# A change to a kernel

A Trainium2 kernel in raw Bass. Each change is traced through the code before it is run; then its result is given, and at the end why.

## The inputs

From the reference program:

~~~python
D_MODEL = 1024
BATCH = 1
SEQ = 256
DEPTH = 2
HEAD_DIM = 64
ROPE_THETA = 10000.0
NORM_EPS = 1e-6
GMLP_GROUPS = 4
GMLP_WIDTH = GMLP_GROUPS * HEAD_DIM
GMLP_CHUNK = 128
DIL_CONFIGS = ((128, 1), (512, 4), (2048, 16))
DIL_HEADS_PER_GROUP = 4
DIL_HEADS = DIL_HEADS_PER_GROUP * len(DIL_CONFIGS)
DIL_WIDTH = DIL_HEADS * HEAD_DIM
DIL_OUT_WIDTH = DIL_HEADS_PER_GROUP * HEAD_DIM
EVEN_IN = 2 * GMLP_WIDTH + 3 * DIL_WIDTH
EVEN_OUT = GMLP_WIDTH + DIL_OUT_WIDTH
MOBA_HEADS = 12
MOBA_WIDTH = MOBA_HEADS * HEAD_DIM
MOBA_BLOCK = 256
MOBA_TOPK = 3
MOBA_Q_CHUNK = 16
CONV_WIDTH = 256
CONV_TAPS = 3
ODD_IN = 3 * MOBA_WIDTH + 3 * CONV_WIDTH
ODD_OUT = MOBA_WIDTH + CONV_WIDTH
D_FF = 2816
N_EXPERTS = 8
TOP_K = 2
D_FF_EXPERT = 3584
N_EVEN = (DEPTH + 1) // 2
N_ODD = DEPTH // 2
kernel_name = "hybrid_gmlp_dilated_moba_shortconv_moe"
_drawn_inputs = setup_inputs
def setup_inputs(seed: int = 0) -> dict:
    key = jax.random.key(seed)
    ks = jax.random.split(key, 22)
    def nrm(k, shape, scale):
        return jax.random.normal(k, shape, jnp.float32) * scale
    def gain(k, shape):
        return 1.0 + 0.02 * jax.random.normal(k, shape, jnp.float32)
    ne, no = N_EVEN, N_ODD
    return {
        'x': nrm(ks[0], (BATCH, SEQ, D_MODEL), 1.0),
        'norm_mix': gain(ks[1], (DEPTH, D_MODEL)),
        'norm_ffn': gain(ks[2], (DEPTH, D_MODEL)),
        'w_in_ab': nrm(ks[3], (ne, D_MODEL, EVEN_IN), D_MODEL ** -0.5),
        'gmlp_v_gain': gain(ks[4], (ne, GMLP_WIDTH)),
        'gmlp_ws': nrm(ks[5], (ne, GMLP_GROUPS, GMLP_CHUNK, GMLP_CHUNK), GMLP_CHUNK ** -0.5),
        'gmlp_bs': 1.0 + 0.1 * jax.random.normal(ks[6], (ne, GMLP_GROUPS, GMLP_CHUNK), jnp.float32),
        'dil_q_gain': gain(ks[7], (ne, HEAD_DIM)),
        'dil_k_gain': gain(ks[8], (ne, HEAD_DIM)),
        'w_out_ab': nrm(ks[9], (ne, EVEN_OUT, D_MODEL), EVEN_OUT ** -0.5),
        'ffn_w_gate': nrm(ks[10], (ne, D_MODEL, D_FF), D_MODEL ** -0.5),
        'ffn_w_up': nrm(ks[11], (ne, D_MODEL, D_FF), D_MODEL ** -0.5),
        'ffn_w_down': nrm(ks[12], (ne, D_FF, D_MODEL), D_FF ** -0.5),
        'w_in_cd': nrm(ks[13], (no, D_MODEL, ODD_IN), D_MODEL ** -0.5),
        'moba_q_gain': gain(ks[14], (no, HEAD_DIM)),
        'moba_k_gain': gain(ks[15], (no, HEAD_DIM)),
        'conv_w': nrm(ks[16], (no, CONV_TAPS, CONV_WIDTH), CONV_TAPS ** -0.5),
        'w_out_cd': nrm(ks[17], (no, ODD_OUT, D_MODEL), ODD_OUT ** -0.5),
        'router_w': nrm(ks[18], (no, D_MODEL, N_EXPERTS), D_MODEL ** -0.5),
        'moe_w_gate': nrm(ks[19], (no, N_EXPERTS, D_MODEL, D_FF_EXPERT), D_MODEL ** -0.5),
        'moe_w_up': nrm(ks[20], (no, N_EXPERTS, D_MODEL, D_FF_EXPERT), D_MODEL ** -0.5),
        'moe_w_down': nrm(ks[21], (no, N_EXPERTS, D_FF_EXPERT, D_MODEL), D_FF_EXPERT ** -0.5),
    }
def setup_inputs(seed=0):
    import zlib
    import numpy as np
    out = dict(_drawn_inputs(seed))
    spreads = {}
    factors = {'gmlp_v_gain': 3.596,
     'dil_q_gain': 3.278,
     'dil_k_gain': 4.932,
     'moba_q_gain': 8.0,
     'moba_k_gain': 8.0}
    for name, (base, spread) in spreads.items():
        noise = np.random.default_rng([zlib.crc32(name.encode()), seed]).standard_normal(out[name].shape)
        drawn = base * np.exp(spread * noise) if base else spread * noise
        out[name] = __import__('jax').numpy.asarray(drawn.astype(out[name].dtype))
    for name, factor in factors.items():
        out[name] = (out[name] * factor).astype(out[name].dtype)
    return out
~~~

## The kernel

This version passes the check below. Parts that the changes do not touch are left out, as marked.

~~~python
from contextlib import ExitStack
import numpy as np
import concourse.bass as bass
from concourse import mybir
F32 = mybir.dt.float32
F32R = mybir.dt.float32r
BF16 = mybir.dt.bfloat16
I32 = mybir.dt.int32
ACT = mybir.ActivationFunctionType
ALU = mybir.AluOpType
AX = mybir.AxisListType
P = 128
SEQ, D = 256, 1024
TT = SEQ // P
KD = D // P
HD = 64
HH = HD // 2
GW = 256
GG = 4
HEADS = 12
QW = HEADS * HD
# ... lines 22 to 27 left out
NEG = -1e30
# ... lines 29 to 31 left out
SPLITS = 4
# ... lines 33 to 39 left out
C_ID, C_IOTA, C_UP, C_ONE = 0, 128, 256, 384
# ... lines 41 to 45 left out
M_DIL0, M_DIL1, M_CAUSAL = 0, 384, 1152
M_COLS = M_CAUSAL + 256
R_MIX, R_FFN, R_BS, R_CONV = 0, 16, 32, 36
R_ROWS = R_CONV + 6
B_DQ, B_DK, B_MQ, B_MK, B_GV = 0, 64, 128, 192, 256
def constant_tables():
# ... lines 52 to 70 left out
    for t, base in ((0, M_DIL0), (1, M_DIL1)):
        keys = P * (t + 1)
# ... lines 73 to 91 left out
    first = {"in_ab": 0}
# ... lines 93 to 116 left out
    for row in (0, 4 * P):
# ... lines 118 to 120 left out
def decoder_trunk(nc, x, norm_mix, norm_ffn, w_in_ab, gmlp_v_gain, gmlp_ws, gmlp_bs, dil_q_gain, dil_k_gain,
                  w_out_ab, ffn_w_gate, ffn_w_up, ffn_w_down, w_in_cd, moba_q_gain, moba_k_gain, conv_w,
                  w_out_cd, router_w, moe_w_gate, moe_w_up, moe_w_down, const_f32, const_mask, out):
    tiles, units, first, widths = weight_stream(w_in_ab[0], w_out_ab[0], ffn_w_gate[0], ffn_w_up[0],
                                                ffn_w_down[0], w_in_cd[0], w_out_cd[0])
# ... lines 126 to 130 left out
    with ExitStack() as ctx:
        base = (nc.sbuf_base + 31) // 32 * 32
        place = [base]
        def at(name, shape, dt, offset):
            return nc.alloc_sbuf_tensor_at(name, [P, *shape], dt, offset=offset)
        def keep(name, shape, dt=F32):
# ... lines 137 to 145 left out
        colpar = keep("col_params", [48])
        router = keep("router", [KD, NE])
        small = keep("small", [352])
# ... lines 149 to 152 left out
        msk = keep("masks", [M_COLS], BF16)
# ... lines 154 to 158 left out
        act_hi = at("act_hi", [KD, SEQ], F32R, R0)
        act_lo = at("act_lo", [KD, SEQ], F32R, R0 + 8192)
        R1 = R0 + 16384
# ... lines 162 to 167 left out
        pqk = at("p_qk", [TT, 2 * QW], F32, R1)
        pv = at("p_v", [TT, QW], F32, R1 + 12288)
        uv = at("p_uv", [TT, 2 * GW], F32, R1 + 18432)
        tmp = at("rope_tmp", [2, QW // 2], F32, R1 + 22528)
        squares = at("head_squares", [TT, QW // 2], F32, R1 + 18432)
# ... lines 173 to 179 stand in the diff
        c_kT = at("c_kT", [6, SEQ], F32, base + C_SLOT * TILE * 4 + 6144)
        c_probs = [at("c_probs0", [512], F32, R1), at("c_probs1", [512], F32, R1 + 2048),
                   at("c_probs2", [512], F32, base + C_SLOT * TILE * 4 + 12288),
                   at("c_probs3", [512], F32, base + C_SLOT * TILE * 4 + 14336)]
        c_probs_t = at("c_probs_T", [2, 512], F32, R1 + 4096)
        c_rope = at("c_rope", [2, QW // 2], F32, R1 + 18432)
        c_oT = at("c_oT", [6, SEQ], F32, R1 + 18432)
        conv_z = at("conv_z", [2, SEQ], F32, R1 + 10240)
# ... lines 188 to 213 left out
        ps = ctx.enter_context(nc.psum_tensor("psum", [P, 8, 512], F32))
        ident = cst[:, C_ID:C_ID + P]
        def sem(name):
            return ctx.enter_context(nc.semaphore(name))
# ... lines 218 to 223 left out
        hi_ready, lo_ready, unit_used = sem("hi_ready"), sem("lo_ready"), sem("unit_used")
# ... lines 225 to 237 left out
        proj_act = sem("proj_act")
# ... lines 239 to 247 left out
        last_ms, last_std, last_rstd = sem("last_ms"), sem("last_std"), sem("last_rstd")
        rows_cleared = sem("rows_cleared")
# ... lines 250 to 255 stand in the diff
        sum_done, res_added = sem("sum_done"), sem("residual_added")
        fsg_ready, fh_ready, fh_hi_ready, fh_lo_ready = (
            sem("ffn_silu_ready"), sem("ffn_h_ready"), sem("ffn_h_hi"), sem("ffn_h_lo"))
        cv_copied, cv_z, cv_ready = sem("conv_copied"), sem("conv_z_ready"), sem("conv_ready")
# ... lines 260 to 274 left out
        SS, MS, SD, RS = 0, 2, 4, 6
        HSS, HMS, HSD, HRS, HN = 16, 72, 128, 184, 56
        MX, NM, LS, RL = 240, 264, 288, 312
# ... lines 278 to 283 left out
        T_GTOK, T_GSLOT, T_SROW = 512, 516, 517
# ... lines 285 to 304 left out
        def split_lo(dve, u):
            if u >= U_MOE:
                return
            w = units[u][4]
            dve.wait_ge(hi_ready, u + 1)
            dve.tensor_tensor(part(wl, u, w), raw_unit(u), part(wh, u, w).bitcast(F32),
                              ALU.subtract).then_inc(lo_ready, 1)
# ... lines 312 to 329 left out
        heads_of = [(n // 4, [g * 4 + n % 4 for g in range(3)]) for n in range(8)]
        C_ITEMS = ([(0, h, 3) for h in (0, 1, 6, 7)] + [(1, h, 2) for h in (0, 1, 4, 5, 8, 9)])
        C_N = len(C_ITEMS)
        C_PAIRS = C_N // 2
        C_FILL = ((2, 2), (1, 1), (1, 1), (1, 1), (1, 1))
        CONV_BANK, C_O_BANK = (0, 1, 1), (2, 3, 2, 3, 4)
        C_O0 = 8
# ... lines 337 to 339 left out
        def c_scores(n, seg):
            keys = c_keys(n)
# ... lines 342 to 345 left out
        def c_rope_part(eng, link, scratch, which, t, h0, n, roped, rooted=True):
# ... lines 347 to 354 left out
            for a, b in ((0, HH), (HH, 0)):
                ins = eng.tensor_tensor(t2[:, :, a:a + HH], v[:, :, b:b + HH],
                                        sin[:, a:a + HH].unsqueeze(1).broadcast_to([P, n, HH]), ALU.mult)
            link(ins)
            if not rooted:
                ins = eng.tensor_tensor(v, t1, t2, ALU.add)
            else:
                link(eng.tensor_tensor(t1, t1, t2, ALU.add))
                rs = head_sums(HRS, which, t)[:, h0:h0 + n]
                ins = eng.tensor_tensor(v, t1, rs.unsqueeze(2).broadcast_to([P, n, HD]), ALU.mult)
            if roped is None:
                link(ins)
# ... lines 367 to 373 stand in the diff
            return flat[:, 0:4 * keys].rearrange("p (s k) -> p s k", k=keys)[:, 0:3, :]
        col_tiles = ((0, 1, 2, "g", 3, 4), (0, 1, 2, 3, 4))
# ... lines 376 to 469 left out
        def _(pool):
# ... lines 471 to 479 left out
            def rope_tables(gq, gk):
                for n, g in enumerate((gq, gk)):
                    gain = rowpar[:, g:g + HD]
                    for half in range(2):
                        lo = half * HH
# ... lines 485 to 499 left out
            for t in range(TT):
                rs = small[:, HRS + t * GG:HRS + (t + 1) * GG]
                step(pool.tensor_tensor(v[:, t], v[:, t], rs.unsqueeze(2).broadcast_to([P, GG, HD]), ALU.mult))
            pool.tensor_tensor(uv[:, :, GW:2 * GW], uv[:, :, GW:2 * GW],
                               rowpar[:, B_GV:B_GV + GW].unsqueeze(1).broadcast_to([P, TT, GW]),
                               ALU.mult).then_inc(gv_ready, 1)
# ... lines 506 to 511 stand in the diff
                v = c_probs[m][:, 0:ns * keys].rearrange("p (s k) -> p s k", s=ns)
                pool.wait_ge(c_recip, m + 1)
                pool.tensor_tensor(v, v, small[:, RL + 3 * m:RL + 3 * m + ns].unsqueeze(2).broadcast_to([P, ns, keys]),
                                   ALU.mult).then_inc(c_p_scaled_pool, 1)
            pool.wait_ge(cv_z, 1)
# ... lines 517 to 520 left out
            for back in (1, 2):
                for c in range(2):
                    step(pool.tensor_scalar(conv_s[:, 0:SEQ - back], conv_z[:, c, 0:SEQ - back],
                                            taps[2 - back][:, c:c + 1], None, ALU.mult))
                    step(pool.tensor_tensor(conv_y[:, c, back:SEQ], conv_y[:, c, back:SEQ],
# ... lines 526 to 533 stand in the diff
            pool.memset(rt[:, T_JG:T_JG + TT * JCOLS], 0.0).then_inc(zeroed, 1)
            pool.tensor_copy(count_t[:, :, :],
# ... lines 536 to 542 left out
            def add_rows():
                pool.indirect_dma_start(
                    out=sums[:, :], out_offset=bass.IndirectOffsetOnAxis(ap=home_row[:, 0:1], axis=0),
                    in_=y[:, :], in_offset=None, bounds_check=SEQ + P - 1, oob_is_err=True,
                    compute_op=ALU.add).then_inc(rows_summed, 16)
# ... lines 548 to 573 left out
        def _(pe):
# ... lines 575 to 652 left out
            def heads_T(i0, i1):
                for i in range(i0, i1):
                    which, b0 = heads_order[i]
# ... lines 656 to 661 left out
                    if i == 4:
                        pe.wait_ge(proj_act, 5)
                    for bb in range(2):
                        for t in range(TT):
                            blk = 2 * b0 + bb
# ... lines 667 to 670 left out
            def gmlp():
                pe.wait_ge(gv_ready, 1)
                pe.wait_ge(wsT_ready, 1)
                for t in range(TT):
                    for g in range(GG):
                        c = (t * GG + g) * HD
                        mm = pe.matmul(ps[:, 6, c:c + HD], ws_t[:, g, :], uv[:, t, GW + g * HD:GW + (g + 1) * HD],
                                       start=True, stop=True)
# ... lines 679 to 733 stand in the diff
                ab_unit(2, (1,))
                x_T(1, 0, 0)
                ab_unit(3, (1,))
                x_T(1, 0, 1)
            def c_heads_q():
                pe.wait_ge(q_roped, 2)
                pe.wait_ge(row_scale_ready, 2)
                for i in range(3):
                    for bb in range(2):
                        for t in range(TT):
                            blk = 2 * i + bb
# ... lines 745 to 760 left out
            def c_scores_pair(p):
# ... lines 762 to 768 left out
                for seg in range(ns):
                    for n in (2 * p, 2 * p + 1):
                        h = C_ITEMS[n][1] + 2 * seg
                        lo = (h % 2) * HD
                        mm = pe.matmul(c_scores(n, seg), c_qT[lo:lo + HD, h // 2, tt * P:(tt + 1) * P],
                                       c_kT[lo:lo + HD, h // 2, 0:P * (tt + 1)], start=True, stop=True)
                        if seg == ns - 1:
                            mm.then_inc(s_done, 1)
            def c_turn(n):
# ... lines 778 to 782 left out
                if n >= 2:
                    pe.wait_ge(pT_ready, C_O0 + n - 1)
                for b in range(ns * (tt + 1)):
                    mm = pe.transpose(ps[:, 6 + n % 2, b * P:(b + 1) * P], c_probs[n % 4][:, b * P:(b + 1) * P], ident)
                mm.then_inc(pT_done, 1)
            def c_output_pair(p):
                tt, _, ns = C_ITEMS[2 * p]
                pe.wait_ge(pT_ready, C_O0 + 2 * p + 2)
                if p == 0:
# ... lines 792 to 798 stand in the diff
                        for half in range(2):
                            h = C_ITEMS[2 * p + half][1] + 2 * seg
                            mm = pe.matmul(ps[half * HD:(half + 1) * HD, C_O_BANK[p], seg * P:(seg + 1) * P],
                                           pv[:, kb, h * HD:(h + 1) * HD], c_probs_t[:, half, b * P:(b + 1) * P],
                                           start=kb == 0, stop=kb == tt)
                mm.then_inc(o_done, 1)
            def conv_half(n):
# ... lines 806 to 808 left out
                if half == 0:
                    pe.wait_ge(lo_ready, u + 1)
                    if i == 0:
                        pe.wait_ge(proj_act, 11)
# ... lines 813 to 820 left out
            def c_attention():
# ... lines 822 to 840 left out
                    c_turn(2 * p + 1)
# ... lines 842 to 864 stand in the diff
                        cs = slice(half * 512, half * 512 + 512)
                        sl = slice(tt * P, tt * P + P)
                        mm = three(bank(2 * tt + half), act_hi[:, n, sl], act_lo[:, n, sl],
                                   wh[:, u % SPLITS, cs], wl[:, u % SPLITS, cs], n == 0, n == 3)
                    if n == 3 and tt == 0:
                        mm.then_inc(sum_done, 1)
                if tts[-1] == 1:
                    mm.then_inc(unit_used, 1)
            def out_first(tt):
# ... lines 874 to 882 stand in the diff
                    if tt == 0 and half == 1:
                        pe.wait_ge(cv_copied, 2)
# ... lines 885 to 888 left out
                if tt == 1:
                    mm.then_inc(unit_used, 1)
            def out_units(n0, n1):
                for n in range(n0, n1):
# ... lines 893 to 899 stand in the diff
                            sl = slice(tt * P, tt * P + P)
                            mm = three(bank(2 * tt + half), act_hi[:, n, sl], act_lo[:, n, sl],
                                       wh[:, u % SPLITS, cs], wl[:, u % SPLITS, cs], False, False)
                    mm.then_inc(unit_used, 1)
            def out_last():
                for tt in range(TT):
                    for n in range(4, 8):
                        u = first["out_cd"] + n
                        k = n
# ... lines 909 to 915 stand in the diff
                            mm = three(bank(2 * tt + half), act_hi[:, k, sl], act_lo[:, k, sl],
                                       wh[:, u % SPLITS, cs], wl[:, u % SPLITS, cs], False, n == 7)
                        if tt == 1:
                            mm.then_inc(unit_used, 1)
# ... lines 920 to 1143 left out
        def _(act):
# ... lines 1145 to 1273 left out
            def heads_T():
                act.wait_ge(unit_used, first["out_ab"])
                for i in (0, 3, 4):
                    which, b0 = heads_order[i]
# ... lines 1278 to 1282 left out
            def project_cd(u0, u1):
                u, c = u0, 0
                while u < u1:
# ... lines 1286 to 1297 left out
                    for which, r in squares_after[1].get(m, ()):
                        act.wait_ge(proj_act, read_act[1][c])
# ... lines 1300 to 1305 left out
                    if m == 2:
                        act.wait_ge(head_ms, 3)
                        act.activation(small[:, HSD + 8:HSD + HN], small[:, HMS + 8:HMS + HN],
                                       ACT.Sqrt).then_inc(head_std, 1)
# ... lines 1310 to 1335 stand in the diff
                    act.wait_ge(qkT_done, 6 + i + 1)
                    act.activation(c_qT[:, 2 * i:2 * i + 2, :], ps[:, 4 + i, :].rearrange("p (b f) -> p b f", b=2),
                                   ACT.Copy).then_inc(qkT_act, 1)
            def c_heads_k(t):
                act.wait_ge(qkT_done, 9 + 2 * t + 1)
                act.activation(c_kT[:, 0:4, t * P:(t + 1) * P], ps[:, k_banks[t][0], :].rearrange("p (b f) -> p b f", b=4),
                               ACT.Copy).then_inc(qkT_act, 1)
                act.wait_ge(qkT_done, 9 + 2 * t + 2)
                act.activation(c_kT[:, 4:6, t * P:(t + 1) * P], ps[:, k_banks[t][1], 0:2 * P].rearrange("p (b f) -> p b f", b=2),
                               ACT.Copy).then_inc(qkT_act, 1)
            def c_exp(n):
                tt, h0, ns = C_ITEMS[n]
                keys = c_keys(n)
                act.wait_ge(max_ready, C_O0 + n + 1)
                for seg in range(ns):
                    v = c_probs[n % 4][:, seg * keys:(seg + 1) * keys]
                    c = 3 * (n % 8) + seg
                    ins = act.activation(v, v, ACT.Exp, bias=small[:, NM + c:NM + c + 1], scale=q_rstd(n)[:, seg:seg + 1],
                                         accum_out=small[:, LS + c:LS + c + 1])
                ins.then_inc(p_ready, 1)
            def c_turned(n):
# ... lines 1357 to 1363 stand in the diff
                c_heads_q()
                split_hi(act, U_V4 + SPLITS)
                c_heads_k(0)
                act.wait_ge(unit_used, first["conv"])
                for tt in range(TT):
                    ins = act.activation(pv[:, tt, 512:QW], ps[:, tt, 0:QW - 512], ACT.Copy, scale=small[:, RS + tt:RS + tt + 1])
                ins.then_inc(proj_act, 1)
# ... lines 1371 to 1375 left out
                for p in range(C_PAIRS):
# ... lines 1377 to 1381 left out
                    if p == C_PAIRS - 1:
                        c_cat_T(0)
                    c_turned(2 * p)
                    c_turned(2 * p + 1)
# ... lines 1386 to 1397 stand in the diff
                for t in range(TT):
                    act.activation(fh0[:, t, :], bank(t), ACT.Silu, scale=small[:, RS + t:RS + t + 1]).then_inc(silu0_ready, 1)
# ... lines 1400 to 1444 left out
            def square(t):
                act.wait_ge(res_added, 8 + 2 * t + 2)
                act.activation(xs[:, t, :], xres[:, t, :], ACT.Square,
                               accum_out=small[:, SS + t:SS + t + 1]).then_inc(square_done, 1)
# ... lines 1449 to 1467 left out
            def first_gathered():
                for k in range(KD):
# ... lines 1470 to 1472 left out
                    ins = act.activation(xg_hi[:, k, :], ps[:, PAIR_BANKS[k // 2], (k % 2) * P:(k % 2 + 1) * P], ACT.Copy,
                                         scale=colpar[:, g:g + 1])
                    if k % 2 == 1:
                        ins.then_inc((first_pair_hi, xg_hi_ready)[k // 2 % 2], 1)
            def gathered(j1):
                for k in range(KD):
# ... lines 1479 to 1481 left out
                    ins = act.activation(xg_hi[:, k, :], ps[:, 1 if k < 4 else 3, (k % 4) * P:(k % 4 + 1) * P], ACT.Copy,
                                         scale=colpar[:, g:g + 1])
# ... lines 1484 to 1493 left out
            for t in range(TT):
                ins = act.activation(rt[:, T_EXP + t:T_EXP + t + 1], rt[:, T_DIFF + t:T_DIFF + t + 1], ACT.Exp,
                                     scale=small[:, RS + t:RS + t + 1])
# ... lines 1497 to 1528 left out
            for half in range(2):
                if half == 1:
                    act.wait_ge(unit_used, later * JOB_UNITS + (U_MOE + JOB_UNITS))
                act.activation(y_hi[:, half * 512:(half + 1) * 512], bank(6 + half), ACT.Copy,
                               scale=rt[:, T_GSLOT:T_GSLOT + 1]).then_inc(last_hi, 1)
        @block.vector
        def _(dve):
            chain = [0]
            def link(ins):
                chain[0] += 1
                ins.then_inc(dve_chain, 1)
                dve.wait_ge(dve_chain, chain[0])
            def x_lo(n, t, half):
                dve.wait_ge(xt_hi, 4 * n + 2 * t + half + 1)
                for kk in range(4):
                    k = 4 * half + kk
                    g = gain_rows[n] + k
                    ins = dve.scalar_tensor_tensor(
# ... lines 1547 to 1700 left out
            def heads_T():
                dve.wait_ge(unit_used, first["out_ab"])
                for i in (1, 2, 5):
                    which, b0 = heads_order[i]
                    dve.wait_ge(qkT_done, i + 1)
# ... lines 1706 to 1750 stand in the diff
                c = 3 * (n % 8)
                m0 = M_CAUSAL + P - tt * P
                dve.wait_ge(s_done, C_O0 + n + 1)
                if n >= 4:
                    dve.wait_ge(pT_done, C_O0 + n - 3)
# ... lines 1756 to 1760 left out
                dve.scalar_tensor_tensor(out=small[:, NM + c:NM + c + ns], in0=small[:, MX + c:MX + c + ns], scalar=-1.0,
                                         in1=q_rstd(n), op0=ALU.mult, op1=ALU.mult).then_inc(max_ready, 1)
            def c_scale(n):
                tt, h0, ns = C_ITEMS[n]
                keys = c_keys(n)
                c = 3 * (n % 8)
                dve.wait_ge(p_ready, C_O0 + n + 1)
                if n < 4:
                    dve.reciprocal(small[:, RL + c:RL + c + ns], small[:, LS + c:LS + c + ns]).then_inc(c_recip, 1)
                    return
                link(dve.reciprocal(small[:, RL + c:RL + c + ns], small[:, LS + c:LS + c + ns]))
                v = c_probs[n % 4][:, 0:ns * keys].rearrange("p (s k) -> p s k", s=ns)
                dve.tensor_tensor(v, v, small[:, RL + c:RL + c + ns].unsqueeze(2).broadcast_to([P, ns, keys]),
                                  ALU.mult).then_inc(c_p_scaled, 1)
            def c_copy(p):
# ... lines 1776 to 1786 stand in the diff
                dve.wait_ge(unit_used, first["conv"] + 2 * z + 2)
                dve.tensor_tensor(dst[:, :, :], ps[:, CONV_BANK[z], :].rearrange("p (c f) -> p c f", c=2),
                                  scale.unsqueeze(1).broadcast_to([P, 2, SEQ]), ALU.mult).then_inc(cv_copied, 1)
            def c_attention():
# ... lines 1791 to 1796 left out
                for p in range(C_PAIRS):
# ... lines 1798 to 1800 left out
                    if p == 0:
                        split_lo(dve, first["conv"] + 3)
                    else:
                        c_copy(p - 1)
                    if p == 0:
# ... lines 1806 to 1821 stand in the diff
                split_lo(dve, first["conv"] + 5 + SPLITS)
# ... lines 1823 to 1835 stand in the diff
                else:
                    dve.wait_ge(unit_used, (U_FFN, U_IN)[n])
                for half in range(2):
                    v = xres[:, t, half * 512:(half + 1) * 512]
                    if n == 0:
                        ins = dve.tensor_tensor(v, v, bank(2 * t + half), ALU.add)
                    else:
                        ins = dve.scalar_tensor_tensor(out=v, in0=bank(4 + 2 * t + half), scalar=small[:, RS + t:RS + t + 1],
                                                       in1=v, op0=ALU.mult, op1=ALU.add)
                    ins.then_inc(res_added, 1)
            def ffn():
                for u in range(U_FFN + 8, U_FFN + 11):
                    split_lo(dve, u)
                dve.wait_ge(unit_used, U_FFN + 8)
# ... lines 1850 to 1980 left out
            def gathered(j1):
                for k in range(KD):
# ... lines 1983 to 1985 left out
                    ins = dve.scalar_tensor_tensor(
# ... lines 1987 to 1990 left out
            def first_gathered():
                for k in range(KD):
# ... lines 1993 to 1995 left out
                    ins = dve.scalar_tensor_tensor(
# ... lines 1997 to 2019 left out
            def gates():
# ... lines 2021 to 2029 left out
                for t in range(TT):
                    ins = dve.scalar_tensor_tensor(out=r(T_GATE + t * NE, NE), in0=r(T_TMP + t * NE, NE), scalar=r(T_G1 + t),
# ... lines 2032 to 2133 left out
        args.append(nc.dram_tensor(name, a.shape, mybir.dt.from_np(a.dtype), kind="ExternalInput").ap())
# ... lines 2135 to 2138 left out
~~~

## The check

Each version is built for the chip and then run in the instruction-level simulator with its race detector on. The run must end, and the outputs must be finite and agree with the reference within bounds. A version can fail by a data race, a semaphore race, a deadlock, NaN or inf, wrong values, a read of memory that it has not written, or a refusal by the build. The simulator fills memory that was never written with NaN and refuses most reads of bytes that still belong to an earlier tile. The race detector takes semaphore waits and drains, with what follows from them, as order. Queue order serves between TensorE's matmuls and transposes, except in the row-tile case below; on another engine it does not order a compute instruction's write after an earlier compute instruction's read, whatever the distance. It also counts as data races, when nothing orders them, two engines on one PSUM bank and 32-partition quadrant, reads included; two matmuls from different row tiles of one tiling mode into one bank and quadrant; and two Pool instructions in which different Q7 cores both read or both write the same 16 partitions, the cores being counted from each operand's start partition. A wait on an engine's compute instruction covers its earlier compute instructions. Most reads of SBUF or PSUM bytes last written under another tensor's name are refused, padding included.

## Change 1, to the kernel above

~~~diff
--- before.py
+++ after.py
@@ -173,7 +173,9 @@
         qT = at("qT", [6, SEQ], F32, R0)
         kT = at("kT", [6, SEQ], F32, R0 + 6144)
         cat_ab = at("cat_ab", [TT, 512], F32, R0 + 12288)
-        probs = at("probs", [2, 768], F32, R1)
+        probs = [at(f"probs{n}", [384], F32, R1 + 1536 * n) for n in range(4)]
+        probs += [at("probs4", [768], F32, R1 + 22528), at("probs5", [768], F32, R1 + 18432),
+                  at("probs6", [768], F32, R1), at("probs7", [768], F32, R1 + 3072)]
         probs_t = at("probs_T", [2, 768], F32, R1 + 6144)
         C_SLOT = (T_MOE - 1) % RING
         c_qT = at("c_qT", [6, SEQ], F32, base + C_SLOT * TILE * 4)
@@ -250,6 +252,7 @@
         qkT_done, qkT_act, qkT_dve = sem("qkT_done"), sem("qkT_act"), sem("qkT_dve")
         gy_done, gcat_ready = sem("gy_done"), sem("gcat_ready")
         s_done, max_ready, p_ready = sem("scores_done"), sem("max_ready"), sem("probs_ready")
+        p_scaled, p_scaled_pool, p_recip = sem("probs_scaled"), sem("probs_scaled_pool"), sem("recip_ready")
         c_p_scaled, c_p_scaled_pool, c_recip = sem("c_probs_scaled"), sem("c_probs_scaled_pool"), sem("c_recip_ready")
         pT_done, pT_ready, o_done, o_ready = sem("probsT_done"), sem("probsT_ready"), sem("o_done"), sem("o_ready")
         ct_done, ct_hi, ct_lo = sem("catT_done"), sem("catT_hi"), sem("catT_lo")
@@ -367,7 +370,9 @@
             else:
                 ins.then_inc(roped, 1)
         score_banks = [(0,), (1,), (2,), (3,), (0, 1), (2, 3), (0, 1), (2, 3)]
-        max_before = [0, 0, 0, 0, 2, 4, 5, 6]
+        P_POOL = (2, 3, 5)
+        P_DVE = (0, 1, 4, 6, 7)
+        O_PAIRS = 4
         def scores_psum(n):
             b, keys = score_banks[n], P * len(score_banks[n])
             flat = ps[:, b[0]:b[0] + len(b), :].rearrange("p b f -> p (b f)")
@@ -506,6 +511,11 @@
             pool.wait_ge(q_roped, 1)
             pool.wait_ge(k_roped, 1)
             rope_tables(B_MQ, B_MK)
+            for i, m in enumerate(P_POOL):
+                keys = 3 * P * (heads_of[m][0] + 1)
+                pool.wait_ge(p_recip, i + 1)
+                pool.tensor_scalar(probs[m][:, 0:keys], probs[m][:, 0:keys], small[:, RL + 3 * m:RL + 3 * m + 1], None,
+                                   ALU.mult).then_inc(p_scaled_pool, 1)
             for m in range(4):
                 tt, h0, ns = C_ITEMS[m]
                 keys = c_keys(m)
@@ -526,8 +536,8 @@
                                             conv_s[:, 0:SEQ - back], ALU.add))
             pool.wait_ge(cv_copied, 2)
             pool.tensor_tensor(conv_y[:, :, :], conv_y[:, :, :], conv_b[:, :, :], ALU.mult).then_inc(cv_ready, 1)
-            pool.wait_ge(ct_lo, 6)
-            pool.wait_ge(o_ready, C_O0 + C_PAIRS)
+            pool.wait_ge(ct_lo, 7)
+            pool.wait_ge(o_ready, C_PAIRS)
             pool.memset(rt[:, T_JP:T_JP + TT * JCOLS], -1.0)
             pool.tensor_copy(rt[:, T_GTOK:T_GTOK + 2 * TT].rearrange("p (t c) -> p t c", t=TT)[:, :, 1:2],
                              cst[:, C_TOK:C_TOK + TT].unsqueeze(2))
@@ -679,55 +689,70 @@
                 mm.then_inc(gy_done, 1)
             def attention():
                 items = heads_of
-                def scores(n):
-                    tt, hs = items[n]
-                    if max_before[n]:
-                        pe.wait_ge(max_ready, max_before[n])
-                    for seg, h in enumerate(hs):
-                        lo = (h % 2) * HD
-                        mm = pe.matmul(scores_psum(n)[:, seg, :], qT[lo:lo + HD, h // 2, tt * P:(tt + 1) * P],
-                                       kT[lo:lo + HD, h // 2, 0:P * (tt + 1)], start=True, stop=True)
-                    mm.then_inc(s_done, 1)
+                def scores_pair(p):
+                    tt = items[2 * p][0]
+                    if p >= 2:
+                        pe.wait_ge(max_ready, 2 * p)
+                    for seg in range(3):
+                        for n in (2 * p, 2 * p + 1):
+                            h = items[n][1][seg]
+                            lo = (h % 2) * HD
+                            mm = pe.matmul(scores_psum(n)[:, seg, :], qT[lo:lo + HD, h // 2, tt * P:(tt + 1) * P],
+                                           kT[lo:lo + HD, h // 2, 0:P * (tt + 1)], start=True, stop=True)
+                            if seg == 2:
+                                mm.then_inc(s_done, 1)
                 def turn(n):
-                    pe.wait_ge(p_ready, n + 1)
-                    if n >= 1:
+                    if n in P_POOL:
+                        pe.wait_ge(p_scaled_pool, P_POOL.index(n) + 1)
+                    else:
+                        pe.wait_ge(p_scaled, P_DVE.index(n) + 1)
+                    if n in (2, 3):
+                        pe.wait_ge(pT_ready, n - 1)
+                    if n >= 4:
                         pe.wait_ge(pT_ready, n)
-                    for b in range(3 * (items[n][0] + 1)):
-                        mm = pe.transpose(ps[:, 4 + b // 4, (b % 4) * P:(b % 4 + 1) * P],
-                                          probs[:, n % 2, b * P:(b + 1) * P], ident)
+                    tt = items[n][0]
+                    for b in range(3 * (tt + 1)):
+                        bk = 4 + b // 4 if tt else 4 + n % 2
+                        mm = pe.transpose(ps[:, bk, (b % 4) * P:(b % 4 + 1) * P], probs[n][:, b * P:(b + 1) * P], ident)
                     mm.then_inc(pT_done, 1)
-                def outputs(n):
-                    tt, hs = items[n]
-                    pe.wait_ge(pT_ready, n + 1)
-                    if n >= 2:
-                        pe.wait_ge(o_ready, n - 1)
-                    if n == 1:
-                        pe.wait_ge(gcat_ready, 1)
-                    for seg, h in enumerate(hs):
+                def output_pair(p):
+                    tt = items[2 * p][0]
+                    pe.wait_ge(pT_ready, 2 * p + 2)
+                    if p == 2:
+                        pe.wait_ge(ct_lo, 1)
+                    for seg in range(3):
                         for kb in range(tt + 1):
                             b = seg * (tt + 1) + kb
-                            mm = pe.matmul(ps[:, 7 - n % 2, 0:HD], probs_t[:, n % 2, b * P:(b + 1) * P],
-                                           pv[:, kb, h * HD:(h + 1) * HD], start=b == 0, stop=b == 3 * (tt + 1) - 1)
+                            for half in range(2):
+                                h = items[2 * p + half][1][seg]
+                                mm = pe.matmul(ps[half * HD:(half + 1) * HD, 7 - tt, p % 2 * P:(p % 2 + 1) * P],
+                                               pv[:, kb, h * HD:(h + 1) * HD], probs_t[:, half, b * P:(b + 1) * P],
+                                               start=b == 0, stop=b == 3 * (tt + 1) - 1)
                     mm.then_inc(o_done, 1)
                 pe.wait_ge(qkT_act, 3)
                 pe.wait_ge(qkT_dve, 3)
-                for n in range(3):
-                    if n == 2:
-                        pe.wait_ge(proj_act, 6)
-                    scores(n)
+                scores_pair(0)
+                pe.wait_ge(proj_act, 6)
+                scores_pair(1)
                 gmlp()
-                for n in range(8):
-                    turn(n)
-                    if n >= 1:
-                        outputs(n - 1)
-                    if n < 5:
-                        scores(n + 3)
-                    if n == 6:
-                        cat_T(0)
-                ab_unit(0, (0, 1))
-                outputs(7)
+                scores_pair(2)
+                turn(0)
+                turn(1)
+                turn(2)
+                output_pair(0)
+                turn(3)
+                scores_pair(3)
+                cat_T()
+                output_pair(1)
+                turn(4)
+                turn(5)
+                ab_unit(0, (0,))
+                output_pair(2)
+                turn(6)
+                ab_unit(0, (1,))
+                turn(7)
                 ab_unit(1, (0,))
-                cat_T(1)
+                output_pair(3)
                 ab_unit(1, (1,))
                 ab_unit(2, (0,))
                 ab_unit(3, (0,))
@@ -792,7 +817,7 @@
                     pe.wait_ge(proj_act, 11)
                     pe.wait_ge(qkT_act, 10)
                 if p in (2, 3):
-                    pe.wait_ge(o_ready, C_O0 + p - 1)
+                    pe.wait_ge(o_ready, p - 1)
                 for seg in range(ns):
                     for kb in range(tt + 1):
                         b = seg * (tt + 1) + kb
@@ -842,23 +867,17 @@
                 out_first(0)
                 c_output_pair(C_PAIRS - 1)
                 out_first(1)
-            def cat_T(r):
-                if r == 0:
-                    pe.wait_ge(gcat_ready, 1)
-                    pe.wait_ge(max_ready, 7)
-                else:
-                    pe.wait_ge(o_ready, 8)
-                    pe.wait_ge(pT_ready, 8)
+            def cat_T():
+                pe.wait_ge(gcat_ready, 1)
                 for bb in range(2):
                     for t in range(TT):
-                        blk = 2 * r + bb
-                        mm = pe.transpose(ps[:, 4 * r, (bb * TT + t) * P:(bb * TT + t + 1) * P],
-                                          cat_ab[:, t, blk * P:(blk + 1) * P], ident)
+                        mm = pe.transpose(ps[:, 6, (bb * TT + t) * P:(bb * TT + t + 1) * P],
+                                          cat_ab[:, t, bb * P:(bb + 1) * P], ident)
                 mm.then_inc(ct_done, 1)
             def ab_unit(n, tts):
                 u = first["out_ab"] + n
                 pe.wait_ge(lo_ready, u + 1)
-                pe.wait_ge(ct_lo, 1 + n // 2)
+                pe.wait_ge(ct_lo, 1 if n < 2 else 2 + tts[0])
                 pe.wait_ge(max_ready, 8)
                 for tt in tts:
                     for half in range(2):
@@ -874,9 +893,9 @@
                 u = first["out_cd"]
                 if tt == 0:
                     pe.wait_ge(lo_ready, u + 1)
-                    pe.wait_ge(ct_lo, 3)
+                    pe.wait_ge(ct_lo, 4)
                 else:
-                    pe.wait_ge(o_ready, C_O0 + 4)
+                    pe.wait_ge(o_ready, 4)
                 for half in range(2):
                     if tt == 0 and half == 0:
                         pe.wait_ge(cv_copied, 1)
@@ -893,7 +912,7 @@
                     u = first["out_cd"] + n
                     pe.wait_ge(lo_ready, u + 1)
                     if n in (2, 4, 6):
-                        pe.wait_ge(ct_lo, 3 + n // 2)
+                        pe.wait_ge(ct_lo, 4 + n // 2)
                     for tt in range(TT):
                         for half in range(2):
                             cs = slice(half * 512, half * 512 + 512)
@@ -909,7 +928,7 @@
                         if tt == 0:
                             pe.wait_ge(lo_ready, u + 1)
                         if tt == 0 and n in (4, 6):
-                            pe.wait_ge(ct_lo, 3 + n // 2)
+                            pe.wait_ge(ct_lo, 4 + n // 2)
                         for half in range(2):
                             cs = slice(half * 512, half * 512 + 512)
                             sl = slice(tt * P, tt * P + P)
@@ -1310,26 +1329,44 @@
                         act.preload_act_table(ACT.Exp)
                     c += 1
             def attention():
-                for n in range(9):
-                    if n < 8:
-                        keys = P * (heads_of[n][0] + 1)
-                        act.wait_ge(max_ready, n + 1)
-                        v = probs[:, n % 2, 0:3 * keys]
-                        c = 3 * n
-                        act.activation(v, v, ACT.Exp, bias=small[:, NM + c:NM + c + 1],
-                                       accum_out=small[:, LS + c:LS + c + 1]).then_inc(p_ready, 1)
-                    if n >= 1:
-                        m = n - 1
-                        nb = 3 * (heads_of[m][0] + 1)
-                        act.wait_ge(pT_done, m + 1)
-                        if m >= 2:
-                            act.wait_ge(o_done, m - 1)
-                        act.activation(probs_t[:, m % 2, 0:nb * P],
-                                       ps[:, 4:6, :].rearrange("p b f -> p (b f)")[:, 0:nb * P],
-                                       ACT.Copy).then_inc(pT_ready, 1)
-                    if n == 7:
-                        cat_T(0)
-                cat_T(1)
+                def exp(n):
+                    keys = 3 * P * (heads_of[n][0] + 1)
+                    act.wait_ge(max_ready, n + 1)
+                    c = 3 * n
+                    act.activation(probs[n][:, 0:keys], probs[n][:, 0:keys], ACT.Exp, bias=small[:, NM + c:NM + c + 1],
+                                   accum_out=small[:, LS + c:LS + c + 1]).then_inc(p_ready, 1)
+                def turned(n):
+                    tt = heads_of[n][0]
+                    w = 3 * P * (tt + 1)
+                    act.wait_ge(pT_done, n + 1)
+                    if n >= 2:
+                        act.wait_ge(o_done, n // 2)
+                    b0 = 4 if tt else 4 + n % 2
+                    act.activation(probs_t[:, n % 2, 0:w],
+                                   ps[:, b0:b0 + 1 + tt, :].rearrange("p b f -> p (b f)")[:, 0:w],
+                                   ACT.Copy).then_inc(pT_ready, 1)
+                def out_hi(t):
+                    act.wait_ge(o_done, 2 * t + 2)
+                    act.wait_ge(s_done, 8)
+                    act.activation(act_hi[:, 2:4, t * P:(t + 1) * P], ps[:, 7 - t, 0:2 * P].rearrange("p (b f) -> p b f", b=2),
+                                   ACT.Copy).then_inc(ct_hi, 1)
+                for n in range(4):
+                    exp(n)
+                turned(0)
+                turned(1)
+                exp(4)
+                exp(5)
+                turned(2)
+                turned(3)
+                cat_T()
+                out_hi(0)
+                turned(4)
+                exp(6)
+                turned(5)
+                exp(7)
+                turned(6)
+                turned(7)
+                out_hi(1)
             def c_heads_q():
                 act.wait_ge(lo_ready, tile_last[T_MOE - 1 - RING] + 1)
                 for i in range(3):
@@ -1357,7 +1394,7 @@
                 tt, h0, ns = C_ITEMS[n]
                 act.wait_ge(pT_done, C_O0 + n + 1)
                 if n >= 2:
-                    act.wait_ge(o_done, C_O0 + n // 2)
+                    act.wait_ge(o_done, O_PAIRS + n // 2)
                 w = ns * (tt + 1) * P
                 act.activation(c_probs_t[:, n % 2, 0:w], ps[:, 6 + n % 2, 0:w], ACT.Copy).then_inc(pT_ready, 1)
             def c_attention():
@@ -1386,12 +1423,12 @@
             def c_cat_T(r):
                 if r == 0:
                     act.wait_ge(unit_used, first["out_cd"])
-                act.wait_ge(o_ready, C_O0 + 3 + r)
+                act.wait_ge(o_ready, 3 + r)
                 act.activation(act_hi[:, 2 * r:2 * r + 2, :], c_oT[:, 2 * r:2 * r + 2, :], ACT.Copy).then_inc(ct_hi, 1)
-            def cat_T(r):
-                act.wait_ge(ct_done, r + 1)
-                act.activation(act_hi[:, 2 * r:2 * r + 2, :],
-                               ps[:, 4 * r, :].rearrange("p (b f) -> p b f", b=2), ACT.Copy).then_inc(ct_hi, 1)
+            def cat_T():
+                act.wait_ge(ct_done, 1)
+                act.wait_ge(s_done, 8)
+                act.activation(act_hi[:, 0:2, :], ps[:, 6, :].rearrange("p (b f) -> p b f", b=2), ACT.Copy).then_inc(ct_hi, 1)
             def ffn():
                 act.wait_ge(rstd_ready, 2)
                 act.wait_ge(unit_used, U_FFN + 4)
@@ -1706,45 +1743,67 @@
                     dve.tensor_copy((qT, kT)[which][:, 2 * b0:2 * b0 + 2, :],
                                     ps[:, heads_banks[i], :].rearrange("p (b f) -> p b f", b=2)).then_inc(qkT_dve, 1)
             def attention():
+                def maximum(n):
+                    keys = P * (heads_of[n][0] + 1)
+                    dve.wait_ge(s_done, n + 1)
+                    if n == 5:
+                        dve.wait_ge(gcat_ready, 1)
+                    if n >= 6:
+                        dve.wait_ge(pT_done, 2 * (n - 6) + 2)
+                    m0 = (M_DIL0, M_DIL1)[heads_of[n][0]]
+                    link(dve.tensor_tensor_reduce(
+                        probs[n][:, 0:3 * keys].rearrange("p (s k) -> p s k", s=3), scores_psum(n),
+                        msk[:, m0:m0 + 3 * keys].rearrange("p (s k) -> p s k", s=3), 1.0, NEG, ALU.add, ALU.max,
+                        small[:, MX + 3 * n:MX + 3 * n + 1]))
+                    dve.tensor_scalar(small[:, NM + 3 * n:NM + 3 * n + 1], small[:, MX + 3 * n:MX + 3 * n + 1],
+                                      -1.0, None, ALU.mult).then_inc(max_ready, 1)
+                def inverse(n):
+                    c = 3 * n
+                    dve.wait_ge(p_ready, n + 1)
+                    ins = dve.reciprocal(small[:, RL + c:RL + c + 1], small[:, LS + c:LS + c + 1])
+                    if n in P_POOL:
+                        ins.then_inc(p_recip, 1)
+                    else:
+                        link(ins)
+                def scale(n):
+                    inverse(n)
+                    keys = 3 * P * (heads_of[n][0] + 1)
+                    dve.tensor_scalar(probs[n][:, 0:keys], probs[n][:, 0:keys], small[:, RL + 3 * n:RL + 3 * n + 1], None,
+                                      ALU.mult).then_inc(p_scaled, 1)
+                def out_lo(t):
+                    dve.wait_ge(ct_hi, 2 + t)
+                    dve.tensor_tensor(act_lo[:, 2:4, t * P:(t + 1) * P], ps[:, 7 - t, 0:2 * P].rearrange("p (b f) -> p b f", b=2),
+                                      act_hi[:, 2:4, t * P:(t + 1) * P].bitcast(F32), ALU.subtract).then_inc(ct_lo, 1)
                 dve.wait_ge(masks_loaded, 16)
-                for n in range(11):
-                    if n < 8:
-                        tt, hs = heads_of[n]
-                        keys = P * (tt + 1)
-                        dve.wait_ge(s_done, n + 1)
-                        if n >= 2:
-                            dve.wait_ge(pT_done, n - 1)
-                        m0 = (M_DIL0, M_DIL1)[tt]
-                        link(dve.tensor_tensor_reduce(
-                            probs[:, n % 2, 0:3 * keys].rearrange("p (s k) -> p s k", s=3), scores_psum(n),
-                            msk[:, m0:m0 + 3 * keys].rearrange("p (s k) -> p s k", s=3), 1.0, NEG, ALU.add, ALU.max,
-                            small[:, MX + 3 * n:MX + 3 * n + 1]))
-                        dve.tensor_scalar(small[:, NM + 3 * n:NM + 3 * n + 1], small[:, MX + 3 * n:MX + 3 * n + 1],
-                                          -1.0, None, ALU.mult).then_inc(max_ready, 1)
-                    if 2 <= n < 2 + SPLITS:
-                        split_lo(dve, first["out_ab"] + n - 2)
-                    if n == 1:
-                        dve.wait_ge(gy_done, 1)
-                        y = ps[:, 6, :].rearrange("p (t g d) -> p t g d", t=TT, g=GG)
-                        for g in range(GG):
-                            ins = dve.scalar_tensor_tensor(
-                                out=cat_ab[:, :, g * HD:(g + 1) * HD], in0=y[:, :, g, :],
-                                scalar=colpar[:, R_BS + g:R_BS + g + 1], in1=uv[:, :, g * HD:(g + 1) * HD],
-                                op0=ALU.add, op1=ALU.mult)
-                        ins.then_inc(gcat_ready, 1)
-                    if n == 9:
-                        cat_T(0)
-                    if n >= 3:
-                        m = n - 3
-                        tt, hs = heads_of[m]
-                        c = 3 * m
-                        dve.wait_ge(p_ready, m + 1)
-                        link(dve.reciprocal(small[:, RL + c:RL + c + 1], small[:, LS + c:LS + c + 1]))
-                        dve.wait_ge(o_done, m + 1)
-                        d0 = GW + (m % 4) * HD
-                        dve.tensor_scalar(cat_ab[:, tt, d0:d0 + HD], ps[:, 7 - m % 2, 0:HD], small[:, RL + c:RL + c + 1],
-                                          None, ALU.mult).then_inc(o_ready, 1)
-                cat_T(1)
+                for n in range(4):
+                    maximum(n)
+                scale(0)
+                scale(1)
+                inverse(2)
+                inverse(3)
+                maximum(4)
+                dve.wait_ge(gy_done, 1)
+                y = ps[:, 6, :].rearrange("p (t g d) -> p t g d", t=TT, g=GG)
+                for g in range(GG):
+                    ins = dve.scalar_tensor_tensor(
+                        out=cat_ab[:, :, g * HD:(g + 1) * HD], in0=y[:, :, g, :],
+                        scalar=colpar[:, R_BS + g:R_BS + g + 1], in1=uv[:, :, g * HD:(g + 1) * HD],
+                        op0=ALU.add, op1=ALU.mult)
+                ins.then_inc(gcat_ready, 1)
+                maximum(5)
+                scale(4)
+                inverse(5)
+                split_lo(dve, first["out_ab"])
+                maximum(6)
+                maximum(7)
+                cat_T()
+                split_lo(dve, first["out_ab"] + 1)
+                scale(6)
+                out_lo(0)
+                scale(7)
+                split_lo(dve, first["out_ab"] + 2)
+                split_lo(dve, first["out_ab"] + 3)
+                out_lo(1)
             def c_max(n):
                 tt, h0, ns = C_ITEMS[n]
                 keys = c_keys(n)
@@ -1776,11 +1835,11 @@
                 tt, h0, ns = C_ITEMS[2 * p]
                 if p == 0:
                     dve.wait_ge(k1_roped, 1)
-                dve.wait_ge(o_done, C_O0 + p + 1)
+                dve.wait_ge(o_done, O_PAIRS + p + 1)
                 dve.tensor_copy(c_oT[:, h0 // 2:h0 // 2 + ns, tt * P:(tt + 1) * P],
                                 ps[:, C_O_BANK[p], 0:ns * P].rearrange("p (s f) -> p s f", s=ns)).then_inc(o_ready, 1)
             def c_cat_T(r):
-                dve.wait_ge(ct_hi, 3 + r)
+                dve.wait_ge(ct_hi, 4 + r)
                 dve.tensor_tensor(act_lo[:, 2 * r:2 * r + 2, :], c_oT[:, 2 * r:2 * r + 2, :],
                                   act_hi[:, 2 * r:2 * r + 2, :].bitcast(F32), ALU.subtract).then_inc(ct_lo, 1)
             def conv_scaled(z, dst, scale):
@@ -1806,16 +1865,16 @@
                         split_lo(dve, first["conv"] + SPLITS)
                         dve.wait_ge(row_square_ready, 1)
                         conv_scaled(0, conv_z, row_scale[:, 1, :])
+                    if p == 2:
+                        dve.wait_ge(unit_used, first["conv"] + 4)
+                        dve.wait_ge(cv_copied, 1)
+                        dve.tensor_tensor(conv_z[:, :, :], conv_z[:, :, :], ps[:, 1, :].rearrange("p (c f) -> p c f", c=2),
+                                          ALU.mult).then_inc(cv_z, 1)
                     if p < C_PAIRS - 1:
                         c_scale(2 * p + 2)
                         c_scale(2 * p + 3)
                     if p >= 1:
                         split_lo(dve, first["conv"] + p + SPLITS)
-                    if p == 2:
-                        dve.wait_ge(unit_used, first["conv"] + 4)
-                        dve.wait_ge(cv_copied, 1)
-                        dve.tensor_tensor(conv_z[:, :, :], conv_z[:, :, :], ps[:, 1, :].rearrange("p (c f) -> p c f", c=2),
-                                          ALU.mult).then_inc(cv_z, 1)
                 c_cat_T(0)
                 conv_scaled(2, conv_b, row_scale[:, 0, :])
                 c_copy(C_PAIRS - 1)
@@ -1823,13 +1882,13 @@
                 c_cat_T(1)
                 split_lo(dve, first["out_cd"] + SPLITS)
                 c_cat_T(2)
-                dve.wait_ge(ct_hi, 6)
+                dve.wait_ge(ct_hi, 7)
                 dve.tensor_tensor(act_lo[:, 6:8, :], conv_y[:, :, :], act_hi[:, 6:8, :].bitcast(F32),
                                   ALU.subtract).then_inc(ct_lo, 1)
-            def cat_T(r):
-                dve.wait_ge(ct_hi, r + 1)
-                dve.tensor_tensor(act_lo[:, 2 * r:2 * r + 2, :], ps[:, 4 * r, :].rearrange("p (b f) -> p b f", b=2),
-                                  act_hi[:, 2 * r:2 * r + 2, :].bitcast(F32), ALU.subtract).then_inc(ct_lo, 1)
+            def cat_T():
+                dve.wait_ge(ct_hi, 1)
+                dve.tensor_tensor(act_lo[:, 0:2, :], ps[:, 6, :].rearrange("p (b f) -> p b f", b=2),
+                                  act_hi[:, 0:2, :].bitcast(F32), ALU.subtract).then_inc(ct_lo, 1)
             def residual(n, t):
                 if t == 0:
                     dve.wait_ge(sum_done, n + 1)
~~~

### Trace

1. Hunks in order.
- `probs` becomes eight tensors: `probs0..3` at R1+0/1536/3072/4608, `probs4` at R1+22528, `probs5` at R1+18432, `probs6` at R1, `probs7` at R1+3072.
- New semaphores are `p_scaled`, `p_scaled_pool`, `p_recip`. New constants are `P_POOL`, `P_DVE`, `O_PAIRS`.
- Pool scales probs 2, 3, 5, and its late waits become `ct_lo` 7 and `o_ready` 5.
- PE attention is paired: outputs transposed into banks 7 and 6, one `cat_T` into bank 6, `ab_unit(0)` split.
- Thresholds on `ct_lo`, `ct_hi`, `o_done`, `o_ready` shift in the odd layer.
- ACT and DVE attention are rewritten with `out_hi` and `out_lo`. The `cv_z` block moves ahead of `c_scale`.

2. Bytes. A 384-column fp32 tile is 1536 B, so `probs0..3` fill R1..R1+6144. `probs_T` starts there and ends at 12288. `pv` is 12288..18432. `probs5` covers 18432..21504, all of `uv` t=0 and the u half of t=1. `probs4` covers 22528..25600, exactly `rope_tmp`. Nothing reaches past an old tensor.

3. Can `maximum(5)` overwrite `uv` while it is needed? PE reads v in `gmlp()`, and DVE reads u in the four `scalar_tensor_tensor`. DVE waits `gy_done` 1, then `maximum(5)` waits `gcat_ready` 1, incremented by the last of the four. That covers the PE reads and the same-engine write after read.

4. Can `maximum(4)` overwrite a live `rope_tmp`? It waits `s_done` 5. PE reached pair 2 after the head transposes and after `gmlp`, which waited `gv_ready`. Roped q and k therefore precede it. The printed part of `rope_tables` shows gain slices only; whether lines 485 onward touch `rope_tmp` is left out.

5. `probs6` lies over `probs0` and `probs1`. `maximum(6)` waits `pT_done` 2, after turns 0 and 1. `probs7` lies over 2 and 3, and `maximum(7)` waits `pT_done` 4. Turns 2 and 3 waited on Pool's scaling, so Pool's accesses are covered too. Both new tensors are written over all 768 columns before ACT reads them, so no old name is read.

6. Scores. Pair 0 uses banks 0 and 1, pair 1 uses 2 and 3. In pair 2, n=4 uses (0,1) and n=5 uses (2,3). Even n has `lo`=0, odd n has 64, since h%2 = n%2. Do different row tiles meet in a bank? n=4 writes bank 1 after n=1 from the other row tile, but `max_ready` 4 stands between, and DVE had waited for n=1's scores. Pair 3 waits 6 and repeats the same row tiles. Pair 1 now writes bank 3 before `turn(0)`, under `proj_act` 6; which reader last held bank 3 is in lines left out.

7. Turns. n=0..3 write bank 4+n%2, three blocks. Turn 2 waits `pT_ready` 1 and turn 3 waits 2, which free banks 4 and 5 respectively. Turn 4 waits 4 and fills banks 4 and 5; turn 5 waits 5, turn 6 waits 6, turn 7 waits 7. ACT reads `b0:b0+1+tt`, the same banks. Scaled counts: `P_DVE.index` gives 1,2,3,4,5 for 0,1,4,6,7, the order of DVE's `scale` calls. Pool's order 2,3,5 matches `p_recip` from `inverse(2)`, `inverse(3)`, `inverse(5)`.

8. Outputs. lhsT is `pv` [128,64], rhs `probs_t` [128,128], result [64,128] at partitions 0 or 64. The halves lie in different quadrants, so one `start` does not clear the other's bits. Pairs 0 and 1 share bank 7 in columns 0..127 and 128..255; the second start comes after the first group closed, and only bits are cleared. Head n%4 lands in block p%2, partitions (n%2)*64, which is concatenation block 2+p%2. `out_hi` copies exactly that to `act_hi[:, 2:4, t]`. Dividing before the product by a sum over all three segments equals the old scaling after it.

9. `probs_t` reuse: `turned(2)` and `(3)` wait `o_done` 1, `(4)` and `(5)` wait 2, `(6)` and `(7)` wait 3. Each is the pair that read both slots.

10. Bank 6 holds gmlp, then `cat_T` (waits `gcat_ready`), then pair 2 (waits `ct_lo` 1, DVE's read, itself after ACT's through `ct_hi`). Bank 7's readers are ordered by `o_done` 2 and `ct_hi` 2. `ab_unit(2,(0,))` waits `ct_lo` 2 and `(2,(1,))` waits 3, so later users find both banks read.

11. `act_hi` 0:4 lies on `qT`, `act_lo` 0:4 on `kT`. ACT waits `s_done` 8 in both copies; DVE's writes follow `maximum(7)`, which waited the same. `cat_ab` at R0+12288 is clear of them.

12. Deadlock walk. PE: pairs 0, 1, gmlp, pair 2 need only maxima 0..3. DVE then runs scales 0 and 1 and inverses 2 and 3, fed by ACT's first four exps, then maximum 4, the gate, maximum 5. ACT's `exp(5)` needs `max_ready` 6 and is supplied. PE's pair 3 follows, giving maxima 6 and 7. ACT `turned(4)`, after `cat_T` and `out_hi(0)`, needs turn 4, which needs `scale(4)`, before maximum 6. `scale(6)` needs `exp(6)`, after `turned(4)`. Pair 2 needs `turned(5)`, whose turn needs Pool's third scale. `turned(6)` needs `o_done` 3, issued before turn 6. `scale(7)` needs `exp(7)`, placed before `turned(6)`. Pair 3 and `out_hi(1)` close the chain. DVE's `out_lo(0)` needs `ct_hi` 2, already given. No cycle.

13. Odd-layer counts. Even attention leaves `ct_hi` and `ct_lo` at 3, `o_done` at 4, `o_ready` at 0. `c_cat_T(r)` waits 4+r, `out_first` 4, n=2,4,6 wait 5,6,7, and the convolution part waits 7. `c_copy` waits 4+p+1; `c_turned` waits 4+n//2. `o_ready` totals 5, matching Pool. `s_done`, `max_ready`, `p_ready` and `pT` counts still leave 8.

14. The `cv_z` block now waits `unit_used` conv+4 before `c_scale(6)`. `C_FILL` gives 4+2+2 halves through p=2, so four units finish beside turns 4 and 5, whose scales ran at p=1. Unit conv+3 was split at p=0. PE's body there is partly left out, but no printed wait needs `c_scale(6)` first.

15. Legality: Pool touches SBUF only, DVE has one PSUM input in `out_lo`, and its inputs are fp32 or bitcast. Weight splits keep their order.

16. No fault was found. The riskiest new access is `probs5` over `uv`, closed by `dve.wait_ge(gcat_ready, 1)`; next is the earlier use of bank 3, guarded by `proj_act` 6. The forecast is a pass, with the residue in omitted lines.

Verdict before the run: it passes the check (chance of passing: 83 in 100).

### Result

The version passed the check. It also gave the right result on a Trainium2 chip.

## Why change 1 passed

A near version failed with a data race:

~~~text
RaceCondition: Single-core race (core 0)
WRITE(probs5_85) without proper synchronization with prior op READ(p_uv_74) which is DVE instruction #126, but this WRITE is only synchronized with DVE instructions through #124.
[cut]
~~~

From that version to this one:

~~~diff
--- before.py
+++ after.py
@@ -694,6 +694,4 @@
                     if p >= 2:
                         pe.wait_ge(max_ready, 2 * p)
-                    if p == 2:
-                        pe.wait_ge(max_ready, 4)
                     for seg in range(3):
                         for n in (2 * p, 2 * p + 1):
@@ -1750,5 +1748,5 @@
                     dve.wait_ge(s_done, n + 1)
                     if n == 5:
-                        dve.wait_ge(gy_done, 1)
+                        dve.wait_ge(gcat_ready, 1)
                     if n >= 6:
                         dve.wait_ge(pT_done, 2 * (n - 6) + 2)
~~~

The easiest place to break is the new `probs5` at R1 + 18432. It covers 3072 bytes of `uv`: all of t = 0 and the u half of t = 1. The four gate `scalar_tensor_tensor` instructions read `uv[:, :, g * HD:(g + 1) * HD]` as `in1`, and `maximum(5)` then writes `probs[5]` on the same engine.

The rule, stated with the check, is that on the Vector engine queue order does not order a write after an earlier read. A wait or an explicit drain is needed, and a wait on an engine's compute instruction covers its earlier compute instructions. Here `if n == 5: dve.wait_ge(gcat_ready, 1)` waits on the increment of the last gate instruction, so all four reads are covered. PE's reads of the v half are covered by `dve.wait_ge(gy_done, 1)` before the gate.

The near version waited for `gy_done` at that place. That semaphore reports PE's products and had already been met before the gate, so it said nothing about the Vector engine's own reads. The message names this pair: `WRITE(probs5_85)` against `READ(p_uv_74)`, DVE instruction #126, with the write synchronized only through #124. That #126 is one of the four gate instructions is likely. What the near version does on a chip is not run.

The trace in hindsight. Step 3 decided it: it placed the hazard at `maximum(5)` over `uv` and closed it with the `gcat_ready` wait, including the same-engine write after read. The near run shows that this wait is needed. Step 16 ranked the same access as riskiest.



Open doubts rested on left-out lines: the last user of `rope_tmp` (step 4), the last reader of bank 3 before pair 1 (step 6), and PE's filling of the convolution units (step 14). The pass shows that the checker found no unordered pair or deadlock there; it does not print the lines that ensure it.

To carry over. When a new buffer is laid over one that the same Vector engine reads before, check that a wait that covers the last of those reads, or an explicit drain, stands before the first write. A wait on another engine's earlier work does not cover them.
